# A change to a kernel

A Trainium2 kernel in Tile for eight cores. Each change is traced through the code before it is run; then its result is given, and at the end why.

## The inputs

From the reference program:

~~~python
D_MODEL = 1024
BATCH = 1
SEQ = 256
DEPTH = 1
SB_HEAD_DIM = 64
SB_WIDTH = D_MODEL
SB_HEADS = SB_WIDTH // SB_HEAD_DIM
QUERY_BLOCK = 128
ML_HEADS = 4
ML_WIDTH = D_MODEL
ML_HEAD_DIM = ML_WIDTH // ML_HEADS
ML_CHUNK = 64
CONV_WIDTH = 4
N_EXPERTS = 32
TOP_K = 4
D_FF = D_MODEL
SWIGLU_LIMIT = 7.0
SWIGLU_ALPHA = 1.702
MOE_BLOCK = 128
N_MOD = 6
EPS = 1e-6
IN_SPLIT = (SB_WIDTH, SB_WIDTH, SB_WIDTH, 2 * ML_WIDTH, ML_WIDTH, ML_WIDTH, ML_HEADS, ML_HEADS, D_MODEL, D_MODEL)
N_IN = 3 * SB_WIDTH + 4 * ML_WIDTH + 2 * ML_HEADS + 2 * D_MODEL
kernel_name = "hybrid_stickbreak_mlstm_moe_adaln"
_drawn_inputs = setup_float32
def setup_float32(seed: int = 0) -> dict:
    key = jax.random.key(0)
    ks = jax.random.split(key, 24)
    f32 = jnp.float32
    nrm = lambda k, shape, s: jax.random.normal(k, shape, f32) * s
    return {
        "x": nrm(ks[0], (BATCH, SEQ, D_MODEL), 1.0),
        "c": nrm(ks[1], (BATCH, D_MODEL), 1.0),
        "ada_w": nrm(ks[2], (DEPTH, D_MODEL, N_MOD * D_MODEL), 0.2 * D_MODEL ** -0.5),
        "ada_b": nrm(ks[3], (DEPTH, N_MOD * D_MODEL), 0.02),
        "norm1_g": 1.0 + nrm(ks[4], (DEPTH, D_MODEL), 0.02),
        "w_in": nrm(ks[5], (DEPTH, D_MODEL, N_IN), D_MODEL ** -0.5),
        "conv_w": nrm(ks[6], (DEPTH, CONV_WIDTH, 2 * ML_WIDTH), CONV_WIDTH ** -0.5),
        "conv_b": nrm(ks[7], (DEPTH, 2 * ML_WIDTH), 0.02),
        "ml_b_i": nrm(ks[8], (DEPTH, ML_HEADS), 0.1),
        "ml_b_f": jnp.broadcast_to(jnp.linspace(3.0, 6.0, ML_HEADS, dtype=f32), (DEPTH, ML_HEADS))
                   + nrm(ks[9], (DEPTH, ML_HEADS), 0.1),
        "ml_norm_g": 1.0 + nrm(ks[10], (DEPTH, ML_WIDTH), 0.02),
        "w_branch_a": nrm(ks[11], (DEPTH, SB_WIDTH, D_MODEL), SB_WIDTH ** -0.5),
        "w_branch_b": nrm(ks[12], (DEPTH, ML_WIDTH, D_MODEL), ML_WIDTH ** -0.5),
        "w_out": nrm(ks[13], (DEPTH, D_MODEL, D_MODEL), D_MODEL ** -0.5),
        "norm2_g": 1.0 + nrm(ks[14], (DEPTH, D_MODEL), 0.02),
        "router_w": nrm(ks[15], (DEPTH, D_MODEL, N_EXPERTS), D_MODEL ** -0.5),
        "router_b": nrm(ks[16], (DEPTH, N_EXPERTS), 0.01),
        "expert_w1": nrm(ks[17], (DEPTH, N_EXPERTS, D_MODEL, 2 * D_FF), D_MODEL ** -0.5),
        "expert_b1": nrm(ks[18], (DEPTH, N_EXPERTS, 2 * D_FF), 0.01),
        "expert_w2": nrm(ks[19], (DEPTH, N_EXPERTS, D_FF, D_MODEL), D_FF ** -0.5),
        "expert_b2": nrm(ks[20], (DEPTH, N_EXPERTS, D_MODEL), 0.01),
        "final_g": 1.0 + nrm(ks[21], (D_MODEL,), 0.02),
    }
def setup_float32(seed=0):
    import zlib
    import numpy as np
    out = dict(_drawn_inputs(seed))
    spreads = {}
    factors = {'ada_b': 3.565,
     'norm1_g': 8.0,
     'conv_w': 3.561,
     'conv_b': 200.0,
     'ml_b_i': 200.0,
     'ml_b_f': 3.798,
     'ml_norm_g': 8.0,
     'norm2_g': 8.0,
     'router_b': 8.0,
     'expert_b1': 31.096,
     'expert_b2': 64.0,
     'final_g': 20.906}
    for name, (base, spread) in spreads.items():
        noise = np.random.default_rng([zlib.crc32(name.encode()), seed]).standard_normal(out[name].shape)
        drawn = base * np.exp(spread * noise) if base else spread * noise
        out[name] = jnp.asarray(drawn.astype(out[name].dtype))
    for name, factor in factors.items():
        out[name] = (out[name] * factor).astype(out[name].dtype)
    return out
def setup_inputs():
    return {k: jnp.asarray(v).astype(jnp.bfloat16) for k, v in setup_float32(0).items()}
~~~

## The kernel

This version passes the check below. Parts that the changes do not touch are left out, as marked.

~~~python
from concourse import mybir
import concourse.bass as bass
BF = mybir.dt.bfloat16
F = mybir.dt.float32
ALU = mybir.AluOpType
ACTF = mybir.ActivationFunctionType
G8 = [list(range(8))]
EPS = 1e-6
CAP = 64
DEPTH = 4
NRING = 14
def input_shard_spec():
    ax = ("core_a", "core_b", "hbm")
    return {
        "ada_w": (None, None, ax),
        "expert_w1": (None, ax, None, None),
        "expert_w2": (None, ax, None, None),
        "expert_b1": (None, ax, None),
        "expert_b2": (None, ax, None),
        "w_out": (None, ("core_a", "core_b"), None),
        "ml_norm_g": (None, ("core_a", "core_b")),
    }
def kernel(tc, ins, outs):
    nc = tc.nc
    V, A, P, T, S = nc.vector, nc.scalar, nc.gpsimd, nc.tensor, nc.sync
    pida = nc.partition_id()
    pid = pida
    hd = pid // 2
    up = pid % 2
    hv, pidv = hd, pid
# ... lines 31 to 34 left out
    with sbp as sb, ringp as ring, wkp as wk, psp as ps:
        nps = [0]
        def bank(name, dt=F, n=512, parts=128):
            return ps.tile([parts, n], dt, name=name, tag="bank")
        def t(name, shape, dt=F, tag=None):
            return sb.tile(shape, dt, name=name, tag=tag or name)
        def slot(name, shape, dt=BF):
            return ring.tile(shape, dt, name=name, tag="ring")
        x2v = ins["x"][0]
        rows = t("rows", [86, 128], BF)
        c8 = t("c8", [8, 128], BF)
        xt = t("xt", [128, 2, 1024], BF, "s1")
        for b in range(2):
            A.dma_start(out=xt[:, b], in_=x2v[b * 128:(b + 1) * 128, :])
        S.dma_start(out=c8[:], in_=ins["c"][0, :].rearrange("(k p) -> k p", p=128))
        adaw = []
        for j in range(2):
            w = slot(f"adaw{j}", [128, 4, 768])
            S.dma_start(out=w[:], in_=ins["ada_w"][0, j * 512:(j + 1) * 512].rearrange("(k p) f -> p k f", p=128))
            adaw.append(w)
        A.dma_start(out=rows[0:48, :], in_=ins["ada_b"][0, :].rearrange("(k p) -> k p", p=128))
        A.dma_start(out=rows[48:56, :], in_=ins["norm1_g"][0, :].rearrange("(k p) -> k p", p=128))
        A.dma_start(out=rows[56:64, :], in_=ins["norm2_g"][0, :].rearrange("(k p) -> k p", p=128))
        A.dma_start(out=rows[84:86, :], in_=ins["ml_norm_g"][0, :].rearrange("(k p) -> k p", p=128))
        for j in range(2):
            A.dma_start(out=rows[64 + 8 * j:72 + 8 * j, :], in_=ins["conv_w"][0, :, bass.ds(hd * 256 + j * 1024, 256)].rearrange("t (c p) -> t c p", p=128))
        for j in range(2):
            A.dma_start(out=rows[80 + 2 * j:82 + 2 * j, :], in_=ins["conv_b"][0, bass.ds(hd * 256 + j * 1024, 256)].rearrange("(c p) -> c p", p=128))
        win = ins["w_in"][0].rearrange("(k p) f -> p k f", p=128)
        SYNC = mybir.DependencyInfo(mybir.DependencyClass.Sync, mybir.DependencyReason.DATA)
        dmas = []
        def big(dst, src):
            h = dst.shape[1] // 2
            for i in range(2):
                d = S.dma_start(out=dst[:, i * h:(i + 1) * h], in_=src[:, i * h:(i + 1) * h])
                if len(dmas) >= DEPTH:
                    tc.add_manual_dep(d.ins, dmas[-DEPTH].ins.name, SYNC, reason="throttle")
                dmas.append(d)
        WQ = slot("WQ", [128, 8, 512])
        WV = slot("WV", [128, 8, 512])
        WX = slot("WX", [128, 8, 512])
        WD = slot("WD", [128, 4096])
        yall = slot("yall", [128, 8, 2, 256])
        wq, wkk = WQ[:, :, 0:256], WQ[:, :, 256:512]
        wv, wg = WV[:, :, 0:256], WV[:, :, 256:512]
        wx, wo = WX[:, :, 0:256], WX[:, :, 256:512]
        wout, wo2 = WD[:, 0:2048].rearrange("p (c f) -> p c f", c=2), WD[:, 2048:4096].rearrange("p (c f) -> p c f", c=2)
        def wload(dst, off):
            big(dst, win[:, :, bass.ds(off, 256)])
        u3 = hd * 256 + up * 3072
        wload(wq, u3)
        wload(wkk, u3 + 1024)
        wif = t("wif", [128, 8, 8], BF)
        S.dma_start(out=wif[:], in_=win[:, :, 7168:7176])
        bif = t("bif", [33, 4], BF)
        S.dma_start(out=bif[0:1, :], in_=ins["ml_b_i"][0:1, :])
        S.dma_start(out=bif[32:33, :], in_=ins["ml_b_f"][0:1, :])
        wload(wv, u3 + 2048)
        wload(wg, hd * 256 + up * 1024 + 7176)
        big(wout, ins["w_out"][0].rearrange("(c p) f -> p c f", p=128))
        rw = t("rw", [128, 8, 32], BF)
        S.dma_start(out=rw[:], in_=ins["router_w"][0].rearrange("(k p) e -> p k e", p=128))
        rb = t("rb", [1, 32], BF)
        S.dma_start(out=rb[:], in_=ins["router_b"][0:1, :])
        xo = t("xo", [128, 256], BF)
        for q in range(4):
            S.dma_start(out=xo[q * 32:(q + 1) * 32, :], in_=x2v[bass.ds(pid * 32, 32), q * 256:(q + 1) * 256])
        fgr = t("fgr", [4, 256], BF)
        S.dma_start(out=fgr[:], in_=ins["final_g"][:].rearrange("(q f) -> q f", q=4))
        b1 = t("b1", [128, 2048], BF)
        w1c, w2c = {}, {}
        def load_expert(e):
            for c in range(4):
                w = ring.tile([128, 8, 2, 256], BF, name=f"w1_{e}_{c}", tag="ring")
                for g in range(2):
                    big(w[:, :, g, :], ins["expert_w1"][0, e].rearrange("(k p) (g c f) -> g c p k f", p=128, g=2, c=4)[g, c])
                w1c[e, c] = w
            for c in range(2):
                if e == 3:
                    w = ring.tile([128, 2, 8, 256], BF, name=f"w2_{e}_{c}", tag="ring")
                    for g in range(2):
                        big(w[:, g], ins["expert_w2"][0, e].rearrange("(k p) (q f) -> q p k f", p=128, q=4)[2 * c + g])
                    w2c[e, c] = w
                    continue
                w = ring.tile([128, 4, 1024], BF, name=f"w2_{e}_{c}", tag="ring")
                for g in range(2):
                    big(w[:, 2 * g:2 * g + 2, :], ins["expert_w2"][0, e].rearrange("(c k p) f -> c p k f", p=128, c=4)[2 * c + g])
                w2c[e, c] = w
        def memset(eng, name, shape, dt, val):
            z = t(name, shape, dt)
            eng.memset(z[:], val)
            return z
        def asel(out, in_, pattern, op, fill, base, cm):
            P.affine_select(out=out, in_=in_, pattern=pattern, compare_op=op, fill=fill, base=base, channel_multiplier=cm)
        onesb = memset(V, "onesb", [128, 128], BF, 1.0)
        onesf = memset(V, "onesf", [128, 256], F, 1.0)
        identb = t("identb", [128, 128], BF)
# ... lines 132 to 157 left out
        iot = t("iot", [128, CAP], F)
        P.iota(iot[:], pattern=[[1, CAP]], base=-1000, channel_multiplier=0, allow_small_or_imprecise_dtypes=True)
        nhalf = memset(V, "nhalf", [128, 2], F, -0.5)
        P.memset(b1[:], 0.0)
        S.dma_start(out=b1[0:4, :], in_=ins["expert_b1"][0])
        b2 = t("b2", [4, 1024], BF)
        S.dma_start(out=b2[:], in_=ins["expert_b2"][0])
        cps = bank("cps", BF, 1024)
        T.transpose(cps[:, 96:104], c8[:], identb[0:8, 0:8])
        cc = t("cc", [128, 8])
        V.tensor_copy(cc[:], cps[:, 96:104])
        cc = cc[:]
        thc = t("thc", [128, 8])
        A.activation(thc[:], cc, ACTF.Tanh, scale=0.5)
        sc = t("sc", [128, 8])
        V.tensor_scalar(sc[:], thc[:], 0.5, 0.5, op0=ALU.mult, op1=ALU.add)
        V.tensor_tensor(sc[:], sc[:], cc, op=ALU.mult)
        chl = t("chl", [128, 8, 2], BF)
        V.tensor_copy(chl[:, :, 0], sc[:])
        V.tensor_tensor(chl[:, :, 1], sc[:], chl[:, :, 0], op=ALU.subtract)
        cps2 = bank("cps2", BF, 1024)
        T.transpose(cps2[:, 0:86], rows[:], identb[0:86, 0:86])
        cols = t("cols", [128, 86])
        V.tensor_copy(cols[:], cps2[:, 0:86])
        mps = bank("mps")
        for j in range(6):
            for k in range(8):
# ... lines 185 to 189 left out
            (r,) = co.sems
            inc = co.remote_dma_broadcast_einops(modg[:], mymod[:], remote_sem=r, repeat="R p f -> S p R f")
            co.wait_inc(r, inc, acquire=[modg[:]])
        ssq = t("ssq", [128, 2])
        for b in range(2):
            sq = t(f"sq{b}", [128, 1024], BF, f"g{b}")
            if b:
                V.tensor_tensor_reduce(sq[:], xt[:, b, :], xt[:, b, :], 1.0, 0.0, ALU.mult, ALU.add, ssq[:, b:b + 1])
            else:
                A.activation(sq[:], xt[:, b, :], ACTF.Square, accum_out=ssq[:, b:b + 1])
        ms = t("ms", [128, 2])
# ... lines 201 to 205 left out
        for b in range(2):
            V.tensor_scalar(dgh[:, b], identf[:], rst[:, b:b + 1], None, op0=ALU.mult)
            V.scalar_tensor_tensor(dgl[:, b], identf[:], rst[:, b:b + 1], dgh[:, b], op0=ALU.mult, op1=ALU.subtract)
        wdiag = t("wdiag", [128, 20, 128], BF, "s6")
        for i in range(20):
            V.tensor_scalar(wdiag[:, i, :], identb[:], cols[:, 64 + i:65 + i], None, op0=ALU.mult)
        xnp = []
        for k2 in range(4):
            xp = bank(f"xp{k2}")
            n = 0
            for k in (2 * k2, 2 * k2 + 1):
                for b in range(2):
                    for dg in (dgh, dgl):
                        T.matmul(xp[:, (k % 2) * 256 + b * 128:(k % 2) * 256 + b * 128 + 128], xt[:, b, k * 128:(k + 1) * 128], dg[:, b], start=(n == 0), stop=(n == 7), skip_group_check=True)
                        n += 1
            xnp.append(xp)
        xn = [xnp[k // 2][:, (k % 2) * 256:(k % 2 + 1) * 256] for k in range(8)]
        mod = t("mod", [128, 48])
        V.tensor_tensor(mod[:], modg[:].rearrange("p r f -> p (r f)"), cols[:, 0:48], op=ALU.add)
        A1 = t("A1", [128, 8])
        V.scalar_tensor_tensor(A1[:], mod[:, 8:16], 1.0, cols[:, 48:56], op0=ALU.add, op1=ALU.mult)
        hh = t("hh", [128, 8, 256], BF, "s3")
        hl = t("hl", [128, 8, 256], BF, "s2")
        for k in range(8):
            if k % 2:
                V.tensor_scalar(hh[:, k, :], xn[k], A1[:, k:k + 1], mod[:, k:k + 1], op0=ALU.mult, op1=ALU.add)
            else:
                A.activation(hh[:, k, :], xn[k], ACTF.Identity, scale=A1[:, k:k + 1], bias=mod[:, k:k + 1])
        mrp = bank("mrp")
        T.transpose(mrp[0:8, 0:128], mod[:, 16:24], identf[:])
        T.transpose(mrp[0:8, 128:256], mod[:, 40:48], identf[:])
        mrow = t("mrow", [8, 256])
        V.tensor_scalar(mrow[:, 0:128], mrp[0:8, 0:128], 0.5, None, op0=ALU.mult)
        V.tensor_copy(mrow[:, 128:256], mrp[0:8, 128:256])
        def projT(dst, w, c, lo=False):
            n = 16 if lo else 8
            for i in range(n):
                k = i // 2 if lo else i
                hx = hl if (lo and i % 2) else hh
                T.matmul(dst, w[:, k, c * 128:(c + 1) * 128], hx[:, k, :], start=(i == 0), stop=(i == n - 1))
        def projV(dst):
            for b in range(2):
                for k in range(8):
                    T.matmul(dst[:, b * 256:(b + 1) * 256], hh[:, k, b * 128:(b + 1) * 128], wv[:, k, :], start=(k == 0), stop=(k == 7))
        yab = t("yab", [128, 2, 256], BF)
        vsb = t("vsb", [128, 2, 256], BF)
        def after(b_, a_):
            tc.add_manual_dep(b_.ins, a_.ins.name, mybir.DependencyInfo(mybir.DependencyClass.NoSync, mybir.DependencyReason.SCHED_ONLY), reason="order")
        thg = t("thg", [128, 512], F)
        gps_ = {}
        def early_prep():
            gp = bank("gp")
            gps_[0] = gp
            for c in range(2):
                projT(gp[:, c * 256:(c + 1) * 256], wg, c)
            for j in range(2):
                gb_ = bank("gb_")
                for k in range(4):
                    T.matmul(gb_[:, k * 128:(k + 1) * 128], selr[:, j * 4 + k, :], mrow[:, 0:128], start=True, stop=True)
                V.tensor_tensor(wo2[:, :, j * 512:(j + 1) * 512], wout[:, :, j * 512:(j + 1) * 512], gb_[:].unsqueeze(1).broadcast_to([128, 2, 512]), op=ALU.mult)
        def gate_tanh():
            A.activation(thg[:], gps_[0][:], ACTF.Tanh, scale=0.5)
        def attention():
# ... lines 269 to 274 left out
            for k in range(8):
                h3 = wk.tile([128, 256], F, name="h3")
# ... lines 277 to 286 left out
            for c in range(2):
# ... lines 288 to 295 left out
                k3s.append(k3)
            V.tensor_copy(vsb[:].rearrange("p b f -> p (b f)"), vps[:])
            yps = [bank(f"yp{c}") for c in range(2)]
            zt = {}
            for c in range(2):
                q3, k3 = q3s[c], k3s[c]
                z2 = [bank(f"z{c}{hx}") for hx in range(2)]
                for ko, lo_, hi_ in ((0, 0, 256), (128, 256, 384)):
                    for hx in range(2):
                        sl = slice(hx * 64, hx * 64 + 64)
                        T.matmul(z2[hx][:, lo_:hi_], k3[sl, ko:ko + 128], q3[sl, ko:256], start=(ko == 0), stop=False, skip_group_check=True)
                for hx in range(2):
                    z = z2[hx]
                    T.matmul(z[:, 0:128], identb[:], negm[:], start=False, stop=False, skip_group_check=True)
                    T.matmul(z[:, 256:384], identb[:], negm[:], start=False, stop=False, skip_group_check=True)
                    sph = t(f"sph{c}{hx}", [128, 384], BF, f"a{2 * c + hx}")
                    A.activation(sph[:], z[:, 0:384], ACTF.Softplus)
                    spz = t(f"spz{c}{hx}", [128, 384], F, f"g{2 * c + hx}")
                    last = A.activation(spz[:], z[:, 0:384], ACTF.Softplus)
                    spl = wk.tile([128, 384], BF, name="spl")
                    V.tensor_tensor(spl[:], spz[:], sph[:], op=ALU.subtract)
                    for sp_ in (sph, spl):
                        T.matmul(z[:, 0:256], ntri[:], sp_[:, 0:256], start=False, stop=False, skip_group_check=True)
                        T.matmul(z[:, 128:256], negone[:], sp_[:, 256:384], start=False, stop=False, skip_group_check=True)
                        T.matmul(z[:, 256:384], ntri[:], sp_[:, 256:384], start=False, stop=sp_ is spl, skip_group_check=True)
                    zs.append((c, hx, z, yps[c]))
            early_prep()
            pre2 = t("pre2", [1, 2])
            ex0 = A.activation(pre2[:], onesf[0:1, 0:2], ACTF.Exp)
            after(ex0, last)
            for c, hx, z, yp in zs:
                aT = t(f"aT{c}{hx}", [128, 384], BF, f"g{2 * c + hx}")
                after(A.activation(aT[:], z[:, 0:384], ACTF.Exp), ex0)
                sl = slice(hx * 64, hx * 64 + 64)
# ... lines 330 to 336 left out
        def mlstm():
            A.dma_start(out=wo, in_=win[:, :, bass.ds(hd * 256 + 6144, 256)])
            A.dma_start(out=wx, in_=ins["w_branch_b"][0, :, bass.ds(hd * 256, 256)].rearrange("(k p) f -> p k f", p=128))
            wsel = memset(V, "wsel", [128, 8, 33], BF, 0.0)
            V.tensor_copy(wsel[:, :, 0:1], wif[:, :, bass.ds(hv, 1)])
            V.tensor_copy(wsel[:, :, 32:33], wif[:, :, bass.ds(hv + 4, 1)])
            gps = bank("gps")
            for k in range(8):
                T.matmul(gps[0:33, 0:256], wsel[:, k, :], hh[:, k, :], start=(k == 0), stop=(k == 7))
            cps_ = []
            for n_, w in enumerate((wq, wkk)):
                cp = bank(f"cp{n_}")
                for c in range(2):
                    projT(cp[:, c * 256:(c + 1) * 256], w, c)
                cps_.append(cp)
            bff = t("bff", [33, 2])
            V.tensor_scalar(bff[32:33, 0:1], bif[32:33, bass.ds(hv, 1)], -1.0, None, op0=ALU.mult)
            V.tensor_copy(bff[0:1, 0:1], bif[0:1, bass.ds(hv, 1)])
            spf = t("spf", [1, 256])
            A.activation(spf[:], gps[32:33, 0:256], ACTF.Softplus, scale=-1.0, bias=bff[32:33, 0:1])
            nB = t("nB", [1, 256])
            V.tensor_tensor_scan(nB[:], onesf[0:1, :], spf[:], 0.0, op0=ALU.mult, op1=ALU.add)
# ... lines 359 to 383 left out
            for n_, (w, c0) in enumerate(((wq, 0), (wkk, 8))):
# ... lines 385 to 388 left out
                else:
                    A.copy(cs[:].rearrange("p c t -> p (c t)"), cp[:])
                dst = t(f"mqk{n_}", [128, 2, 256], BF, f"a{2 + n_}")
                cv = bank(f"cv{n_}")
                for c in range(2):
                    o = cv[:, c * 256:(c + 1) * 256]
                    T.matmul(o, wdiag[:, c0 + 6 + c, :], cs[:, c, :], start=(c == 0), stop=False, skip_group_check=True)
                    T.matmul(o, wdiag[:, 16 + 2 * n_ + c, :], onesb2[:], start=False, stop=False, skip_group_check=True)
                    for tap in (2, 1, 0):
                        d = 3 - tap
                        T.matmul(o[:, d:256], wdiag[:, c0 + 2 * tap + c, :], cs[:, c, 0:256 - d], start=False, stop=(tap == 0 and c == 1), skip_group_check=True)
                th = t(f"th{n_}", [128, 512], F, f"g{3 if n_ else 0}")
                A.activation(th[:], cv[:], ACTF.Tanh, scale=0.5)
                V.scalar_tensor_tensor(dst[:].rearrange("p c t -> p (c t)"), th[:], 1.0, cv[:], op0=ALU.add, op1=ALU.mult)
                qks.append(dst)
            mq, mk = qks
            vps = bank("vps2")
            projV(vps)
            A.copy(vsb[:].rearrange("p b f -> p (b f)"), vps[:])
            sps = bank("sps")
            for c in range(2):
                T.matmul(sps[:, 0:256], mk[:, c, 0:128], mq[:, c, :], start=(c == 0), stop=False, skip_group_check=True)
            for c in range(2):
                T.matmul(sps[:, 256:384], mk[:, c, 128:256], mq[:, c, 128:256], start=False, stop=(c == 1), skip_group_check=True)
            ST = t("ST", [128, 384], BF, "zb0")
# ... lines 414 to 422 left out
            nsq = t("nsq", [128, 512], BF, "zb1")
            A.activation(nsq[:], num[:], ACTF.Square)
            for b in range(2):
                for c in range(2):
                    T.matmul(dps[:, 2 + b:3 + b], nsq[:, c * 256 + b * 128:c * 256 + b * 128 + 128], onesq[:, 0:1], start=False, stop=(b == 1 and c == 1), skip_group_check=True)
            op_ = bank("op_")
            for c in range(2):
                projT(op_[:, c * 256:(c + 1) * 256], wo, c)
            tho = t("tho", [128, 512], F, "g0")
            A.activation(tho[:], op_[:], ACTF.Tanh, scale=0.5)
            dab = t("dab", [128, 2])
            A.activation(dab[:], dps[:, 0:2], ACTF.Abs)
            V.tensor_tensor(dab[:], dab[:], emt[:], op=ALU.max)
            dsq = t("dsq", [128, 2])
# ... lines 437 to 441 left out
            for b in range(2):
                dg = wk.tile([128, 128], F, name="dg")
                V.tensor_scalar(dg[:], identf[:], rh[:, b:b + 1], None, op0=ALU.mult)
                T.matmul(rhb[:, b * 128:(b + 1) * 128], onesf[:, 0:128], dg[:], start=True, stop=True)
            ngh = t("ngh", [128, 2])
            V.tensor_scalar(ngh[:], cols[:, 84:86], 0.5, None, op0=ALU.mult)
            rhs_ = t("rhs_", [128, 256], F, "d0")
            A.copy(rhs_[:], rhb[:, 0:256])
            V.scalar_tensor_tensor(tho[:], tho[:], 1.0, num[:], op0=ALU.add, op1=ALU.mult)
            for c in range(2):
                V.scalar_tensor_tensor(yab[:, c, :], tho[:, c * 256:(c + 1) * 256], ngh[:, c:c + 1], rhs_[:], op0=ALU.mult, op1=ALU.mult)
        onesq = memset(V, "onesq", [128, 128], BF, 1.0 / 256)
        onesb2 = memset(V, "onesb2", [128, 256], BF, 1.0)
        with tc.If(up < 1) as cmp:
            attention()
        with cmp.Else():
            mlstm()
            early_prep()
            gate_tanh()
        with tc.collective(replica_groups=G8, shared_outs=[yall[:]], sems=1) as co:
            (r,) = co.sems
            inc = co.remote_dma_broadcast_einops(yall[:], yab[:], remote_sem=r, repeat="R p c f -> S p R c f")
            co.wait_inc(r, inc, acquire=[yall[:]])
        ysel = t("ysel", [128, 4, 512], BF, "s2")
        yav = yall[:].rearrange("p (h u) c t -> p h u (c t)", u=2)
        for i in range(2):
            (A.copy if i else V.tensor_copy)(ysel[:, 2 * i:2 * i + 2, :], yav[:, 2 * i:2 * i + 2, bass.ds(up, 1), :].rearrange("p h u t -> p (h u) t"))
        mp = bank("mp")
        for c in range(2):
            for k in range(8):
                T.matmul(mp[:, c * 256:(c + 1) * 256], wx[:, k, c * 128:(c + 1) * 128], ysel[:, k // 2, (k % 2) * 256:(k % 2 + 1) * 256], start=(k == 0), stop=(k == 7))
        mT = t("mT", [128, 2, 2, 128], BF)
        for c in range(2):
# ... lines 475 to 488 left out
        def late_prep():
# ... lines 490 to 494 left out
            for j in range(2):
                gb2 = bank("gb2")
                for k in range(4):
                    T.matmul(gb2[:, k * 128:(k + 1) * 128], selr[:, j * 4 + k, :], mrow[:, 128:256], start=True, stop=True)
                A.copy(g2f[:, j * 512:(j + 1) * 512], gb2[:])
            V.tensor_tensor(b2[:], b2[:], g2f[0:4, :], op=ALU.mult)
            A2 = t("A2", [128, 8])
            V.scalar_tensor_tensor(A2[:], mod[:, 32:40], 1.0, cols[:, 56:64], op0=ALU.add, op1=ALU.mult)
            rwf = t("rwf", [128, 8, 32], F, "a1")
            rwh = t("rwh", [128, 8, 64], BF, "a2")
            rw3 = t("rw3", [128, 8, 32], F, "a0")
            V.tensor_copy(rw3[:], rw[:])
            V.tensor_tensor(rwf[:], rw3[:], A2[:].unsqueeze(2).broadcast_to([128, 8, 32]), op=ALU.mult)
            V.tensor_copy(rwh[:, :, 0:32], rwf[:])
# ... lines 509 to 523 left out
        gq, g2f, A2, rwh, rbb = late_prep()
# ... lines 525 to 528 left out
        V.tensor_tensor(x2[:], xr[:, 0:256], xo[:], op=ALU.add)
        def rms_scale(xx, name, toks=False):
            sqs = t(name + "q", [128, 256], F, "d1")
            s1 = t(name + "s", [128, 1])
# ... lines 533 to 600 left out
        for k in range(8):
# ... lines 602 to 604 left out
            if k % 2:
                A.activation(hg[:, k, :], g_[:, 0:4 * CAP], ACTF.Identity, scale=A2[:, k:k + 1], bias=mod[:, 24 + k:25 + k])
            else:
                V.tensor_scalar(hg[:, k, :], g_[:, 0:4 * CAP], A2[:, k:k + 1], mod[:, 24 + k:25 + k], op0=ALU.mult, op1=ALU.add)
        for e in range(4):
            load_expert(e)
        def prep_combine():
            Wh = t("Wh", [128, 2, 4])
            V.tensor_scalar(Wh[:], Wo[:], 0.5, None, op0=ALU.mult)
            SW = t("SW", [128, 2, 4, 2, CAP], BF, "g0")
            for b in range(2):
                for d in range(2):
                    V.tensor_tensor(SW[:, b, :, d, :], Sm[:, b], Wh[:, b].unsqueeze(2).broadcast_to([128, 4, CAP]), op=ALU.mult)
            SWT = t("SWT", [128, 2, 4, 128], BF, "g1")
            for b in range(2):
                sp2 = bank("sp2", BF, 1024)
                for e in range(4):
                    T.transpose(sp2[:, e * 128:(e + 1) * 128], SW[:, b, e].rearrange("p d n -> p (d n)"), identb[:])
                V.tensor_copy(SWT[:, b].rearrange("p e t -> p (e t)"), sp2[:, 0:512])
            wtp = bank("wtp")
            for b in range(2):
                T.transpose(wtp[0:4, b * 128:(b + 1) * 128], Wo[:, b, :], identf[:])
            WT4 = t("WT4", [4, 2, 128], BF)
            V.tensor_copy(WT4[:].rearrange("p b t -> p (b t)"), wtp[0:4, 0:256])
            acc = [[bank(f"acc{b}{j}") for j in range(2)] for b in range(2)]
            for b in range(2):
                for j in range(2):
                    T.matmul(acc[b][j][:], WT4[:, b, :], b2[:, j * 512:(j + 1) * 512], start=True, stop=False, skip_group_check=True)
            return SWT, acc
        for e in range(4):
            act = wk.tile([128, 8, CAP], BF, name="act")
            xe = hg[:, :, e * CAP:(e + 1) * CAP]
            for c in range(4):
# ... lines 638 to 646 left out
                gt = wk.tile([128, n], F, name="gt")
                V.tensor_scalar(gt[:], gl[:, 0:n], 7.0, None, op0=ALU.min)
                tg = wk.tile([128, n], F, name="tg")
                A.activation(tg[:], gt[:], ACTF.Tanh, scale=0.851)
                lt = wk.tile([128, n], F, name="lt")
# ... lines 652 to 662 left out
            ys = wk.tile([128, 512], BF, name="ys")
# ... lines 664 to 670 left out
        with tc.collective(replica_groups=G8, shared_outs=[ra2[:]], sems=4) as co:
            incs = []
            for q in range(4):
# ... lines 674 to 678 left out
                yz = wk.tile([128, 256], BF, name="yz")
# ... lines 680 to 713 left out
~~~

## The check

Each version is built for the chip and then run in the instruction-level simulator with its race detector on. The run must end, and the outputs must be finite and agree with the reference within bounds. A version can fail by a data race, a semaphore race, a deadlock, NaN or inf, wrong values, a read of memory that it has not written, or a refusal by the build. The simulator fills memory that was never written with NaN and refuses most reads of bytes that still belong to an earlier tile. Tile gives a tile its slot at its first write; tiles of one tag take their slots in the order in which the code first writes them, while other ready work may be reordered; a deadlock over slots is found when the kernel is built.

## Change 1, to the kernel above

~~~diff
--- before.py
+++ after.py
@@ -41,25 +41,22 @@
         def slot(name, shape, dt=BF):
             return ring.tile(shape, dt, name=name, tag="ring")
         x2v = ins["x"][0]
-        rows = t("rows", [86, 128], BF)
+        rows = t("rows", [56, 128], BF)
+        rows2 = t("rows2", [10, 128], BF)
+        cwb = t("cwb", [10, 256], BF)
         c8 = t("c8", [8, 128], BF)
         xt = t("xt", [128, 2, 1024], BF, "s1")
-        for b in range(2):
-            A.dma_start(out=xt[:, b], in_=x2v[b * 128:(b + 1) * 128, :])
+        A.dma_start(out=xt[:], in_=x2v.rearrange("(b p) d -> p b d", p=128))
         S.dma_start(out=c8[:], in_=ins["c"][0, :].rearrange("(k p) -> k p", p=128))
         adaw = []
         for j in range(2):
             w = slot(f"adaw{j}", [128, 4, 768])
             S.dma_start(out=w[:], in_=ins["ada_w"][0, j * 512:(j + 1) * 512].rearrange("(k p) f -> p k f", p=128))
             adaw.append(w)
-        A.dma_start(out=rows[0:48, :], in_=ins["ada_b"][0, :].rearrange("(k p) -> k p", p=128))
-        A.dma_start(out=rows[48:56, :], in_=ins["norm1_g"][0, :].rearrange("(k p) -> k p", p=128))
-        A.dma_start(out=rows[56:64, :], in_=ins["norm2_g"][0, :].rearrange("(k p) -> k p", p=128))
-        A.dma_start(out=rows[84:86, :], in_=ins["ml_norm_g"][0, :].rearrange("(k p) -> k p", p=128))
+        S.dma_start(out=rows[0:48, :], in_=ins["ada_b"][0, :].rearrange("(k p) -> k p", p=128))
+        S.dma_start(out=rows[48:56, :], in_=ins["norm1_g"][0, :].rearrange("(k p) -> k p", p=128))
         for j in range(2):
-            A.dma_start(out=rows[64 + 8 * j:72 + 8 * j, :], in_=ins["conv_w"][0, :, bass.ds(hd * 256 + j * 1024, 256)].rearrange("t (c p) -> t c p", p=128))
-        for j in range(2):
-            A.dma_start(out=rows[80 + 2 * j:82 + 2 * j, :], in_=ins["conv_b"][0, bass.ds(hd * 256 + j * 1024, 256)].rearrange("(c p) -> c p", p=128))
+            S.dma_start(out=cwb[4 * j:4 * j + 4, :], in_=ins["conv_w"][0, :, bass.ds(hd * 256 + j * 1024, 256)])
         win = ins["w_in"][0].rearrange("(k p) f -> p k f", p=128)
         SYNC = mybir.DependencyInfo(mybir.DependencyClass.Sync, mybir.DependencyReason.DATA)
         dmas = []
@@ -84,42 +81,12 @@
         u3 = hd * 256 + up * 3072
         wload(wq, u3)
         wload(wkk, u3 + 1024)
+        S.dma_start(out=cwb[8:10, :], in_=ins["conv_b"][0].rearrange("(j f) -> j f", j=2)[:, bass.ds(hd * 256, 256)])
         wif = t("wif", [128, 8, 8], BF)
         S.dma_start(out=wif[:], in_=win[:, :, 7168:7176])
-        bif = t("bif", [33, 4], BF)
-        S.dma_start(out=bif[0:1, :], in_=ins["ml_b_i"][0:1, :])
-        S.dma_start(out=bif[32:33, :], in_=ins["ml_b_f"][0:1, :])
         wload(wv, u3 + 2048)
         wload(wg, hd * 256 + up * 1024 + 7176)
         big(wout, ins["w_out"][0].rearrange("(c p) f -> p c f", p=128))
-        rw = t("rw", [128, 8, 32], BF)
-        S.dma_start(out=rw[:], in_=ins["router_w"][0].rearrange("(k p) e -> p k e", p=128))
-        rb = t("rb", [1, 32], BF)
-        S.dma_start(out=rb[:], in_=ins["router_b"][0:1, :])
-        xo = t("xo", [128, 256], BF)
-        for q in range(4):
-            S.dma_start(out=xo[q * 32:(q + 1) * 32, :], in_=x2v[bass.ds(pid * 32, 32), q * 256:(q + 1) * 256])
-        fgr = t("fgr", [4, 256], BF)
-        S.dma_start(out=fgr[:], in_=ins["final_g"][:].rearrange("(q f) -> q f", q=4))
-        b1 = t("b1", [128, 2048], BF)
-        w1c, w2c = {}, {}
-        def load_expert(e):
-            for c in range(4):
-                w = ring.tile([128, 8, 2, 256], BF, name=f"w1_{e}_{c}", tag="ring")
-                for g in range(2):
-                    big(w[:, :, g, :], ins["expert_w1"][0, e].rearrange("(k p) (g c f) -> g c p k f", p=128, g=2, c=4)[g, c])
-                w1c[e, c] = w
-            for c in range(2):
-                if e == 3:
-                    w = ring.tile([128, 2, 8, 256], BF, name=f"w2_{e}_{c}", tag="ring")
-                    for g in range(2):
-                        big(w[:, g], ins["expert_w2"][0, e].rearrange("(k p) (q f) -> q p k f", p=128, q=4)[2 * c + g])
-                    w2c[e, c] = w
-                    continue
-                w = ring.tile([128, 4, 1024], BF, name=f"w2_{e}_{c}", tag="ring")
-                for g in range(2):
-                    big(w[:, 2 * g:2 * g + 2, :], ins["expert_w2"][0, e].rearrange("(c k p) f -> c p k f", p=128, c=4)[2 * c + g])
-                w2c[e, c] = w
         def memset(eng, name, shape, dt, val):
             z = t(name, shape, dt)
             eng.memset(z[:], val)
@@ -158,16 +125,58 @@
         iot = t("iot", [128, CAP], F)
         P.iota(iot[:], pattern=[[1, CAP]], base=-1000, channel_multiplier=0, allow_small_or_imprecise_dtypes=True)
         nhalf = memset(V, "nhalf", [128, 2], F, -0.5)
+        w1c, w2c = {}, {}
+        def load_expert(e, small=()):
+            small = list(small)
+            for c in range(4):
+                w = ring.tile([128, 8, 2, 256], BF, name=f"w1_{e}_{c}", tag="ring")
+                for g in range(2):
+                    big(w[:, :, g, :], ins["expert_w1"][0, e].rearrange("(k p) (g c f) -> g c p k f", p=128, g=2, c=4)[g, c])
+                w1c[e, c] = w
+                if small:
+                    small.pop(0)()
+            for c in range(2):
+                if e == 3:
+                    w = ring.tile([128, 2, 8, 256], BF, name=f"w2_{e}_{c}", tag="ring")
+                    for g in range(2):
+                        big(w[:, g], ins["expert_w2"][0, e].rearrange("(k p) (q f) -> q p k f", p=128, q=4)[2 * c + g])
+                    w2c[e, c] = w
+                    continue
+                w = ring.tile([128, 4, 1024], BF, name=f"w2_{e}_{c}", tag="ring")
+                for g in range(2):
+                    big(w[:, 2 * g:2 * g + 2, :], ins["expert_w2"][0, e].rearrange("(c k p) f -> c p k f", p=128, c=4)[2 * c + g])
+                w2c[e, c] = w
+        rw = t("rw", [128, 8, 32], BF)
+        rb = t("rb", [1, 32], BF)
+        xo = t("xo", [128, 256], BF)
+        fgr = t("fgr", [4, 256], BF)
+        bif = t("bif", [33, 4], BF)
+        b1 = t("b1", [128, 2048], BF)
+        b2 = t("b2", [4, 1024], BF)
+        def small0():
+            S.dma_start(out=rw[:], in_=ins["router_w"][0].rearrange("(k p) e -> p k e", p=128))
+            S.dma_start(out=rb[:], in_=ins["router_b"][0:1, :])
+        def small1():
+            for q in range(4):
+                S.dma_start(out=xo[q * 32:(q + 1) * 32, :], in_=x2v[bass.ds(pid * 32, 32), q * 256:(q + 1) * 256])
+        def small2():
+            S.dma_start(out=fgr[:], in_=ins["final_g"][:].rearrange("(q f) -> q f", q=4))
+            S.dma_start(out=b1[0:4, :], in_=ins["expert_b1"][0])
+            S.dma_start(out=b2[:], in_=ins["expert_b2"][0])
+        S.dma_start(out=rows2[0:8, :], in_=ins["norm2_g"][0, :].rearrange("(k p) -> k p", p=128))
+        S.dma_start(out=rows2[8:10, :], in_=ins["ml_norm_g"][0, :].rearrange("(k p) -> k p", p=128))
+        S.dma_start(out=bif[0:1, :], in_=ins["ml_b_i"][0:1, :])
+        S.dma_start(out=bif[32:33, :], in_=ins["ml_b_f"][0:1, :])
         P.memset(b1[:], 0.0)
-        S.dma_start(out=b1[0:4, :], in_=ins["expert_b1"][0])
-        b2 = t("b2", [4, 1024], BF)
-        S.dma_start(out=b2[:], in_=ins["expert_b2"][0])
+        load_expert(0, (small0, small1, small2))
         cps = bank("cps", BF, 1024)
         T.transpose(cps[:, 96:104], c8[:], identb[0:8, 0:8])
         cc = t("cc", [128, 8])
         V.tensor_copy(cc[:], cps[:, 96:104])
         cc = cc[:]
         thc = t("thc", [128, 8])
+        pre0 = t("pre0", [1, 2])
+        A.activation(pre0[:], onesf[0:1, 0:2], ACTF.Tanh)
         A.activation(thc[:], cc, ACTF.Tanh, scale=0.5)
         sc = t("sc", [128, 8])
         V.tensor_scalar(sc[:], thc[:], 0.5, 0.5, op0=ALU.mult, op1=ALU.add)
@@ -175,10 +184,6 @@
         chl = t("chl", [128, 8, 2], BF)
         V.tensor_copy(chl[:, :, 0], sc[:])
         V.tensor_tensor(chl[:, :, 1], sc[:], chl[:, :, 0], op=ALU.subtract)
-        cps2 = bank("cps2", BF, 1024)
-        T.transpose(cps2[:, 0:86], rows[:], identb[0:86, 0:86])
-        cols = t("cols", [128, 86])
-        V.tensor_copy(cols[:], cps2[:, 0:86])
         mps = bank("mps")
         for j in range(6):
             for k in range(8):
@@ -190,6 +195,18 @@
             (r,) = co.sems
             inc = co.remote_dma_broadcast_einops(modg[:], mymod[:], remote_sem=r, repeat="R p f -> S p R f")
             co.wait_inc(r, inc, acquire=[modg[:]])
+        cps2 = bank("cps2", BF, 1024)
+        T.transpose(cps2[:, 0:56], rows[:], identb[0:56, 0:56])
+        for c in range(2):
+            T.transpose(cps2[:, 64 + 16 * c:74 + 16 * c], cwb[:, c * 128:(c + 1) * 128], identb[0:10, 0:10])
+        T.transpose(cps2[:, 96:106], rows2[:], identb[0:10, 0:10])
+        cols = t("cols", [128, 56])
+        V.tensor_copy(cols[:], cps2[:, 0:56])
+        ccol = t("ccol", [128, 32])
+        V.tensor_copy(ccol[:, 0:10], cps2[:, 64:74])
+        V.tensor_copy(ccol[:, 16:26], cps2[:, 80:90])
+        col2 = t("col2", [128, 10])
+        V.tensor_copy(col2[:], cps2[:, 96:106])
         ssq = t("ssq", [128, 2])
         for b in range(2):
             sq = t(f"sq{b}", [128, 1024], BF, f"g{b}")
@@ -206,9 +223,6 @@
         for b in range(2):
             V.tensor_scalar(dgh[:, b], identf[:], rst[:, b:b + 1], None, op0=ALU.mult)
             V.scalar_tensor_tensor(dgl[:, b], identf[:], rst[:, b:b + 1], dgh[:, b], op0=ALU.mult, op1=ALU.subtract)
-        wdiag = t("wdiag", [128, 20, 128], BF, "s6")
-        for i in range(20):
-            V.tensor_scalar(wdiag[:, i, :], identb[:], cols[:, 64 + i:65 + i], None, op0=ALU.mult)
         xnp = []
         for k2 in range(4):
             xp = bank(f"xp{k2}")
@@ -220,6 +234,13 @@
                         n += 1
             xnp.append(xp)
         xn = [xnp[k // 2][:, (k % 2) * 256:(k % 2 + 1) * 256] for k in range(8)]
+        wdiag = t("wdiag", [128, 2, 10, 128], BF, "s6")
+        for c in range(2):
+            for i in range(10):
+                V.tensor_scalar(wdiag[:, c, i, :], identb[:], ccol[:, 16 * c + i:16 * c + i + 1], None, op0=ALU.mult)
+        wsel = memset(P, "wsel", [128, 8, 33], BF, 0.0)
+        V.tensor_copy(wsel[:, :, 0:1], wif[:, :, bass.ds(hv, 1)])
+        V.tensor_copy(wsel[:, :, 32:33], wif[:, :, bass.ds(hv + 4, 1)])
         mod = t("mod", [128, 48])
         V.tensor_tensor(mod[:], modg[:].rearrange("p r f -> p (r f)"), cols[:, 0:48], op=ALU.add)
         A1 = t("A1", [128, 8])
@@ -227,7 +248,7 @@
         hh = t("hh", [128, 8, 256], BF, "s3")
         hl = t("hl", [128, 8, 256], BF, "s2")
         for k in range(8):
-            if k % 2:
+            if k % 4 == 3:
                 V.tensor_scalar(hh[:, k, :], xn[k], A1[:, k:k + 1], mod[:, k:k + 1], op0=ALU.mult, op1=ALU.add)
             else:
                 A.activation(hh[:, k, :], xn[k], ACTF.Identity, scale=A1[:, k:k + 1], bias=mod[:, k:k + 1])
@@ -253,11 +274,13 @@
             tc.add_manual_dep(b_.ins, a_.ins.name, mybir.DependencyInfo(mybir.DependencyClass.NoSync, mybir.DependencyReason.SCHED_ONLY), reason="order")
         thg = t("thg", [128, 512], F)
         gps_ = {}
-        def early_prep():
-            gp = bank("gp")
-            gps_[0] = gp
-            for c in range(2):
-                projT(gp[:, c * 256:(c + 1) * 256], wg, c)
+        def early_prep(part):
+            if part == 0:
+                gp = bank("gp")
+                gps_[0] = gp
+                for c in range(2):
+                    projT(gp[:, c * 256:(c + 1) * 256], wg, c)
+                return
             for j in range(2):
                 gb_ = bank("gb_")
                 for k in range(4):
@@ -296,7 +319,7 @@
                 k3s.append(k3)
             V.tensor_copy(vsb[:].rearrange("p b f -> p (b f)"), vps[:])
             yps = [bank(f"yp{c}") for c in range(2)]
-            zt = {}
+            z4 = {}
             for c in range(2):
                 q3, k3 = q3s[c], k3s[c]
                 z2 = [bank(f"z{c}{hx}") for hx in range(2)]
@@ -308,6 +331,12 @@
                     z = z2[hx]
                     T.matmul(z[:, 0:128], identb[:], negm[:], start=False, stop=False, skip_group_check=True)
                     T.matmul(z[:, 256:384], identb[:], negm[:], start=False, stop=False, skip_group_check=True)
+                    z4[c, hx] = z
+            for c in range(2):
+                if c:
+                    early_prep(0)
+                for hx in range(2):
+                    z = z4[c, hx]
                     sph = t(f"sph{c}{hx}", [128, 384], BF, f"a{2 * c + hx}")
                     A.activation(sph[:], z[:, 0:384], ACTF.Softplus)
                     spz = t(f"spz{c}{hx}", [128, 384], F, f"g{2 * c + hx}")
@@ -319,7 +348,6 @@
                         T.matmul(z[:, 128:256], negone[:], sp_[:, 256:384], start=False, stop=False, skip_group_check=True)
                         T.matmul(z[:, 256:384], ntri[:], sp_[:, 256:384], start=False, stop=sp_ is spl, skip_group_check=True)
                     zs.append((c, hx, z, yps[c]))
-            early_prep()
             pre2 = t("pre2", [1, 2])
             ex0 = A.activation(pre2[:], onesf[0:1, 0:2], ACTF.Exp)
             after(ex0, last)
@@ -337,9 +365,6 @@
         def mlstm():
             A.dma_start(out=wo, in_=win[:, :, bass.ds(hd * 256 + 6144, 256)])
             A.dma_start(out=wx, in_=ins["w_branch_b"][0, :, bass.ds(hd * 256, 256)].rearrange("(k p) f -> p k f", p=128))
-            wsel = memset(V, "wsel", [128, 8, 33], BF, 0.0)
-            V.tensor_copy(wsel[:, :, 0:1], wif[:, :, bass.ds(hv, 1)])
-            V.tensor_copy(wsel[:, :, 32:33], wif[:, :, bass.ds(hv + 4, 1)])
             gps = bank("gps")
             for k in range(8):
                 T.matmul(gps[0:33, 0:256], wsel[:, k, :], hh[:, k, :], start=(k == 0), stop=(k == 7))
@@ -349,6 +374,9 @@
                 for c in range(2):
                     projT(cp[:, c * 256:(c + 1) * 256], w, c)
                 cps_.append(cp)
+            vps = bank("vps2")
+            projV(vps)
+            A.copy(vsb[:].rearrange("p b f -> p (b f)"), vps[:])
             bff = t("bff", [33, 2])
             V.tensor_scalar(bff[32:33, 0:1], bif[32:33, bass.ds(hv, 1)], -1.0, None, op0=ALU.mult)
             V.tensor_copy(bff[0:1, 0:1], bif[0:1, bass.ds(hv, 1)])
@@ -392,19 +420,23 @@
                 cv = bank(f"cv{n_}")
                 for c in range(2):
                     o = cv[:, c * 256:(c + 1) * 256]
-                    T.matmul(o, wdiag[:, c0 + 6 + c, :], cs[:, c, :], start=(c == 0), stop=False, skip_group_check=True)
-                    T.matmul(o, wdiag[:, 16 + 2 * n_ + c, :], onesb2[:], start=False, stop=False, skip_group_check=True)
+                    T.matmul(o, wdiag[:, c, 4 * n_ + 3, :], cs[:, c, :], start=(c == 0), stop=False, skip_group_check=True)
+                    T.matmul(o, wdiag[:, c, 8 + n_, :], onesb2[:], start=False, stop=False, skip_group_check=True)
                     for tap in (2, 1, 0):
                         d = 3 - tap
-                        T.matmul(o[:, d:256], wdiag[:, c0 + 2 * tap + c, :], cs[:, c, 0:256 - d], start=False, stop=(tap == 0 and c == 1), skip_group_check=True)
+                        T.matmul(o[:, d:256], wdiag[:, c, 4 * n_ + tap, :], cs[:, c, 0:256 - d], start=False, stop=(tap == 0 and c == 1), skip_group_check=True)
                 th = t(f"th{n_}", [128, 512], F, f"g{3 if n_ else 0}")
                 A.activation(th[:], cv[:], ACTF.Tanh, scale=0.5)
                 V.scalar_tensor_tensor(dst[:].rearrange("p c t -> p (c t)"), th[:], 1.0, cv[:], op0=ALU.add, op1=ALU.mult)
                 qks.append(dst)
             mq, mk = qks
-            vps = bank("vps2")
-            projV(vps)
-            A.copy(vsb[:].rearrange("p b f -> p (b f)"), vps[:])
+            op_ = bank("op_")
+            for c in range(2):
+                projT(op_[:, c * 256:(c + 1) * 256], wo, c)
+            tho = t("tho", [128, 512], F, "g0")
+            A.activation(tho[:], op_[:], ACTF.Tanh, scale=0.5)
+            early_prep(0)
+            gate_tanh()
             sps = bank("sps")
             for c in range(2):
                 T.matmul(sps[:, 0:256], mk[:, c, 0:128], mq[:, c, :], start=(c == 0), stop=False, skip_group_check=True)
@@ -425,11 +457,6 @@
             for b in range(2):
                 for c in range(2):
                     T.matmul(dps[:, 2 + b:3 + b], nsq[:, c * 256 + b * 128:c * 256 + b * 128 + 128], onesq[:, 0:1], start=False, stop=(b == 1 and c == 1), skip_group_check=True)
-            op_ = bank("op_")
-            for c in range(2):
-                projT(op_[:, c * 256:(c + 1) * 256], wo, c)
-            tho = t("tho", [128, 512], F, "g0")
-            A.activation(tho[:], op_[:], ACTF.Tanh, scale=0.5)
             dab = t("dab", [128, 2])
             A.activation(dab[:], dps[:, 0:2], ACTF.Abs)
             V.tensor_tensor(dab[:], dab[:], emt[:], op=ALU.max)
@@ -444,7 +471,7 @@
                 V.tensor_scalar(dg[:], identf[:], rh[:, b:b + 1], None, op0=ALU.mult)
                 T.matmul(rhb[:, b * 128:(b + 1) * 128], onesf[:, 0:128], dg[:], start=True, stop=True)
             ngh = t("ngh", [128, 2])
-            V.tensor_scalar(ngh[:], cols[:, 84:86], 0.5, None, op0=ALU.mult)
+            V.tensor_scalar(ngh[:], col2[:, 8:10], 0.5, None, op0=ALU.mult)
             rhs_ = t("rhs_", [128, 256], F, "d0")
             A.copy(rhs_[:], rhb[:, 0:256])
             V.scalar_tensor_tensor(tho[:], tho[:], 1.0, num[:], op0=ALU.add, op1=ALU.mult)
@@ -456,16 +483,21 @@
             attention()
         with cmp.Else():
             mlstm()
-            early_prep()
-            gate_tanh()
+        onesw = memset(P, "onesw", [128, 512], BF, 0.0)
+        def warm(n):
+            wb = bank("wb")
+            for i in range(n):
+                T.matmul(wb[:], identb[:], onesw[:], start=True, stop=True)
         with tc.collective(replica_groups=G8, shared_outs=[yall[:]], sems=1) as co:
             (r,) = co.sems
             inc = co.remote_dma_broadcast_einops(yall[:], yab[:], remote_sem=r, repeat="R p c f -> S p R c f")
             co.wait_inc(r, inc, acquire=[yall[:]])
+        early_prep(1)
+        warm(6)
         ysel = t("ysel", [128, 4, 512], BF, "s2")
         yav = yall[:].rearrange("p (h u) c t -> p h u (c t)", u=2)
         for i in range(2):
-            (A.copy if i else V.tensor_copy)(ysel[:, 2 * i:2 * i + 2, :], yav[:, 2 * i:2 * i + 2, bass.ds(up, 1), :].rearrange("p h u t -> p (h u) t"))
+            V.tensor_copy(ysel[:, 2 * i:2 * i + 2, :], yav[:, 2 * i:2 * i + 2, bass.ds(up, 1), :].rearrange("p h u t -> p (h u) t"))
         mp = bank("mp")
         for c in range(2):
             for k in range(8):
@@ -499,7 +531,7 @@
                 A.copy(g2f[:, j * 512:(j + 1) * 512], gb2[:])
             V.tensor_tensor(b2[:], b2[:], g2f[0:4, :], op=ALU.mult)
             A2 = t("A2", [128, 8])
-            V.scalar_tensor_tensor(A2[:], mod[:, 32:40], 1.0, cols[:, 56:64], op0=ALU.add, op1=ALU.mult)
+            V.scalar_tensor_tensor(A2[:], mod[:, 32:40], 1.0, col2[:, 0:8], op0=ALU.add, op1=ALU.mult)
             rwf = t("rwf", [128, 8, 32], F, "a1")
             rwh = t("rwh", [128, 8, 64], BF, "a2")
             rw3 = t("rw3", [128, 8, 32], F, "a0")
@@ -606,7 +638,7 @@
                 A.activation(hg[:, k, :], g_[:, 0:4 * CAP], ACTF.Identity, scale=A2[:, k:k + 1], bias=mod[:, 24 + k:25 + k])
             else:
                 V.tensor_scalar(hg[:, k, :], g_[:, 0:4 * CAP], A2[:, k:k + 1], mod[:, 24 + k:25 + k], op0=ALU.mult, op1=ALU.add)
-        for e in range(4):
+        for e in range(1, 4):
             load_expert(e)
         def prep_combine():
             Wh = t("Wh", [128, 2, 4])
~~~

### Trace

1. The hunks, in order:
- `rows` shrinks to 56 rows; `rows2` [10,128] and `cwb` [10,256] are new; `xt` loads in one DMA; small loads move from the ACT queue to SP.
- The `conv_b` load moves after `wkk`; `bif`, `rw`, `rb`, `xo`, `fgr`, `b1` and `load_expert` leave this place.
- They reappear after `nhalf`; `load_expert(0, ...)` runs there (tag "ring"); `pre0` is added.
- `cps2` and `cols` move behind the first collective; `ccol` and `col2` are new.
- `wdiag` becomes [128,2,10,128] (tag s6) and moves; `wsel` moves out of `mlstm`; `hh` is split differently between ACT and DVE.
- `early_prep` takes a part; attention's z loop splits (tag "bank").
- In `mlstm`, `vps2`, `op_`, `tho` (tag g0), `gp` and the gate move up; the taps are reindexed.
- `onesw`, `warm` and `early_prep(1)` come after the branch; `ysel` is copied on DVE only.
- `A2` reads `col2`; the late loop is `range(1, 4)`.

2. The transposed columns. `cwb[4 * j:4 * j + 4, :]` puts tap t of half j in row 4j+t, and `cwb[8:10, :]` puts the bias of half j in row 8+j. The bias view `"(j f) -> j f"` with j=2 has rows of 1024, so `bass.ds(hd * 256, 256)` gives offset j*1024+hd*256, the old address. Rows 0..3, 4..7 and 8..9 fill all ten before the transpose.

For c=0 the output is `cps2[:, 64:74]`, for c=1 `cps2[:, 80:90]`, and `rows2` goes to 96:106. None overlap columns 0:56. The Trainium skill says a 2-byte PE transpose writes two elements at a time as one 4-byte word; starts 0, 64, 80, 96 and counts 56, 10, 10, 10 are all even, so no pair spills or zeroes a neighbour. The clearing of written-bits harms nothing, since no matmul accumulates in that bank.

3. Are the taps reindexed properly? Old row for half n, tap t, block c was 64+8n+2t+c; the matmul used `c0 + 2 * tap + c`, c0=0 or 8. New: `wdiag[:, c, 4 * n_ + tap, :]`. For n=0, tap 3: index 3, row 3 of `cwb`. For n=1, tap 0: index 4, row 4. The bias is index 8+n. `ccol` columns read are 0..9 and 16..25, exactly the two copied ranges; 10..15 stay unwritten and unread. All correspond.

4. Readers of the shrunk `cols`. Printed reads are `cols[:, 0:48]` and `cols[:, 48:56]`, both inside 56. Former 56:64 is now `col2[:, 0:8]` (norm2 rows 0..7), former 84:86 is `col2[:, 8:10]` (ml_norm rows 8..9). Left-out lines cannot be checked. `mod` is formed after `cols`, so moving `cols` past the collective removes no producer.

5. Can the ring run out of slots or hang? First writes before the branch: adaw0, adaw1, WQ, WV, WD are 5. Expert 0 adds four `w1` and two `w2` tiles: 11. The next printed first write of WX is the branch's load, 12; `yall` is 13; `w1_1_0` is 14 = `NRING`. So nothing needed for attention or `mlstm` waits on a release. The other 17 expert tiles reuse first adaw0, adaw1, WQ, WV, WD, WX, `yall` (7), all finished without later experts, then expert 0's six tiles and four of expert 1's. Expert 0 needs none of those loads. No cycle.

The throttle in `big` always names `dmas[-DEPTH]`, an earlier DMA, so its chain points backward.

6. Small loads. `small.pop(0)()` runs after c=0, 1, 2, so all three functions run and c=3 finds an empty list. `P.memset(b1[:], 0.0)` stands before `load_expert(0, ...)`, hence before the DMA into `b1[0:4, :]`; Tile orders these overlapping writes. `rw`, `rb`, `xo`, `fgr`, `b2` and `bif` are all written before their printed readers in `late_prep`, the residual and `mlstm`.

7. PSUM in attention. The loop now holds z00, z01, z10, z11 before the first Softplus. Then `gp` is written inside c=1, and `yp0`, `yp1` are first written by the later part. Previously the four z banks were also all live by the end. Each z starts its bank with `start=(ko == 0)`, and columns 256:384 then find their bits clear and overwrite. `gp` is another bank, so its start clears nothing of z. The order `sph`, `spz`, `spl`, then the accumulating matmuls survives for each z. `z4` carries the right bank to `zs`.

8. `mlstm` moves. Does `tho` in tag g0 collide? `th0` also uses g0, but its last read, the `dst` product for n=0, precedes. `tho` now lives across the left-out part between `ST` and `nsq`; a g0 tile there would matter, and that part is not shown. The printed tiles there, `ST` and `nsq`, use zb0 and zb1. `op_` is read by the Tanh, `gp` by `gate_tanh()`, so both banks release before `sps` and its successors need them. `vsb` is filled earlier, before its use, from `hh` and `wv`, both loaded.

9. `early_prep(1)` after the branch. `gb_` is built from `selr` and `mrow`, then `wo2` is written once, before its later reader behind `mT`. It no longer depends on which branch ran. `wout` was loaded by `big(wout, ...)`. The `thg` gate is now computed inside `mlstm`; attention's call lies in left-out lines that the diff does not alter.

10. Engine legality. `wsel` and `onesw` are SBUF, so POOL memsets are allowed; DVE writes `wsel` columns 0 and 32 after the memset by tile dependency. `warm` writes [128,512] fp32, one bank, six times from the same engine in order; nobody reads `wb`, and zeros times identity stay finite. `pre0` reads `onesf`, filled earlier. `hh` for k=2 on ACT and k=3 on DVE read the same xp bank; the skill names ACT and DVE reads in one bank as a collision, but Tile serialises that pair within one tensor.

11. Space. `cwb` 512, `rows2` 256, `ccol` 128, `onesw` 1024 and small ones come to about 2 KiB per partition, less the `cols` saving. The total cannot be formed from the printed lines.

12. Weighing. No fault was found in the printed lines. The riskiest new access is expert 0's early claim of six ring slots before WX and `yall`; the count of 13 by `yall` against `NRING = 14` closes it. The remaining doubts are tag g0 in the unseen part of `mlstm` and the unsummed space. The forecast is a pass.

Verdict before the run: it passes the check (chance of passing: 82 in 100).

### Result

The version passed the check.

## Why change 1 passed

A near version read memory that it had not written, or went out of bounds:

~~~text
concourse.bass_interp.WorkerFailure: Worker process crashed during simulation: 2 (exit code 1), 3 (exit code 1), 5 (exit code 1), 6 (exit code 1), 8 (exit code 1)
Worker 2 raised RuntimeError: Attempt to read data for psum tensor cps2_307 (id: 3) accessed memory that's partially uninitialized
(The other workers' errors are in this exception's `raised`, and on stderr.)
~~~

From that version to this one:

~~~diff
--- before.py
+++ after.py
@@ -204,5 +204,6 @@
         V.tensor_copy(cols[:], cps2[:, 0:56])
         ccol = t("ccol", [128, 32])
-        V.tensor_copy(ccol[:, 0:26], cps2[:, 64:90])
+        V.tensor_copy(ccol[:, 0:10], cps2[:, 64:74])
+        V.tensor_copy(ccol[:, 16:26], cps2[:, 80:90])
         col2 = t("col2", [128, 10])
         V.tensor_copy(col2[:], cps2[:, 96:106])
~~~

The place where the near version broke is a gap in `cps2`. Three kinds of transposes fill columns 0:56, then `64 + 16 * c:74 + 16 * c`, that is 64:74 and 80:90, then 96:106. Columns 56:64, 74:80 and 90:96 are never written.

The passing version copies only what a transpose wrote: `ccol[:, 0:10]` from 64:74 and `ccol[:, 16:26]` from 80:90. The other copies read 0:56 and 96:106. Later, `wdiag` uses `ccol[:, 16 * c + i:16 * c + i + 1]` for i from 0 to 9, so columns 0..9 and 16..25, all copied.

The near version made one copy, `V.tensor_copy(ccol[:, 0:26], cps2[:, 64:90])`. Its 26 columns include six unwritten ones, 74 to 79. The message names psum tensor `cps2_307` and says the read "accessed memory that's partially uninitialized", which fits that single differing line. The six values would have landed in `ccol` columns 10..15, which nothing printed reads.

The rule, from the check's text and the message, is that a copy such as this one, which reads unwritten memory, fails even when the values go unused. What the near version does on a chip was not run.

The trace in hindsight. The forecast was right. Steps 2 and 3 decided it: the outputs 64:74 and 80:90 and "exactly the two copied ranges" keep every `ccol` copy inside written columns. Step 3 tracked the unread `ccol` gap but did not spell out that `cps2` 74:80 is unwritten, and step 12 ranked the ring slots above it.



Step 7 assumed which unseen line first writes `yp0` and `yp1`. Step 8 left tag g0 open, and step 11 the space total. The pass settles these for this build and simulated run; it settles nothing about the chip.

To carry over. When small transposes are packed into one PSUM tile at padded starts, compare each copy's column range with the written columns, gaps included, even where the copied gap is never used.
